# A change to a kernel

A Trainium2 kernel in raw Bass. Each change is traced through the code before it is run; then its result is given, and at the end why.

## The inputs

From the reference program:

~~~python
D_MODEL = 1024
BATCH = 1
SEQ = 1024
DEPTH = 1
N_META = 16
EPS = 1e-6
MLA_HEADS = 8
Q_LORA_RANK = 384
KV_LORA_RANK = 256
QK_NOPE_DIM = 128
QK_ROPE_DIM = 64
V_HEAD_DIM = 128
MLA_WIDTH = MLA_HEADS * V_HEAD_DIM
ROPE_THETA = 10000.0
Q_BLOCK = 128
HGRN_KEY_DIM = 128
HGRN_HEADS = D_MODEL // HGRN_KEY_DIM
HGRN_VAL_DIM = D_MODEL // HGRN_HEADS
HGRN_K_WIDTH = HGRN_HEADS * HGRN_KEY_DIM
HGRN_V_WIDTH = HGRN_HEADS * HGRN_VAL_DIM
CHUNK = 64
SUB_CHUNK = 16
N_SUB = CHUNK // SUB_CHUNK
HGRN_PAD = CHUNK - N_META
D_FF = -(-8 * D_MODEL // (3 * 256)) * 256
IN_SIZES = [Q_LORA_RANK, KV_LORA_RANK, QK_ROPE_DIM,
            HGRN_K_WIDTH, HGRN_K_WIDTH, HGRN_K_WIDTH, HGRN_V_WIDTH, HGRN_V_WIDTH,
            D_MODEL, D_MODEL]
IN_WIDTH = int(sum(IN_SIZES))
IN_SPLIT = [int(v) for v in np.cumsum(IN_SIZES)[:-1]]
kernel_name = "hybrid_mla_hgrn2_gated_encoder"
_drawn_inputs = setup_inputs
def setup_inputs(seed: int = 0) -> dict:
    key = jax.random.key(seed)
    ks = jax.random.split(key, 20)
    f32 = jnp.float32
    nrm = lambda k, shape, fan_in: jax.random.normal(k, shape, f32) * fan_in ** -0.5
    gain = lambda k, shape: 1.0 + 0.02 * jax.random.normal(k, shape, f32)
    return {
        "x": jax.random.normal(ks[0], (BATCH, SEQ, D_MODEL), f32),
        "meta_tokens": jax.random.normal(ks[1], (N_META, D_MODEL), f32),
        "g_mix_pre": gain(ks[2], (DEPTH, D_MODEL)),
        "w_in": nrm(ks[3], (DEPTH, D_MODEL, IN_WIDTH), D_MODEL),
        "g_cq": gain(ks[4], (DEPTH, Q_LORA_RANK)),
        "g_ckv": gain(ks[5], (DEPTH, KV_LORA_RANK)),
        "w_uq": nrm(ks[6], (DEPTH, Q_LORA_RANK, MLA_HEADS * (QK_NOPE_DIM + QK_ROPE_DIM)), Q_LORA_RANK),
        "w_ukv": nrm(ks[7], (DEPTH, KV_LORA_RANK, MLA_HEADS * (QK_NOPE_DIM + V_HEAD_DIM)), KV_LORA_RANK),
        "lb_logits": 0.1 * jax.random.normal(ks[8], (DEPTH + 1, 2, HGRN_K_WIDTH), f32),
        "g_hgrn": gain(ks[9], (DEPTH, HGRN_VAL_DIM)),
        "w_o": nrm(ks[10], (DEPTH, D_MODEL, D_MODEL), D_MODEL),
        "g_mix_post": gain(ks[11], (DEPTH, D_MODEL)),
        "g_ffn_pre": gain(ks[12], (DEPTH, D_MODEL)),
        "w_gate": nrm(ks[13], (DEPTH, D_MODEL, D_FF), D_MODEL),
        "w_up": nrm(ks[14], (DEPTH, D_MODEL, D_FF), D_MODEL),
        "w_down": nrm(ks[15], (DEPTH, D_FF, D_MODEL), D_FF),
        "g_ffn_post": gain(ks[16], (DEPTH, D_MODEL)),
    }
def setup_inputs(seed=0):
    import zlib
    import numpy as np
    out = dict(_drawn_inputs(seed))
    spreads = {}
    factors = {'meta_tokens': 2.798,
     'g_cq': 8.0,
     'g_ckv': 8.0,
     'lb_logits': 22.475,
     'g_hgrn': 25.128,
     'g_mix_post': 3.428,
     'g_ffn_pre': 3.474,
     'g_ffn_post': 17.473}
    for name, (base, spread) in spreads.items():
        noise = np.random.default_rng([zlib.crc32(name.encode()), seed]).standard_normal(out[name].shape)
        drawn = base * np.exp(spread * noise) if base else spread * noise
        out[name] = __import__('jax').numpy.asarray(drawn.astype(out[name].dtype))
    for name, factor in factors.items():
        out[name] = (out[name] * factor).astype(out[name].dtype)
    return out
~~~

## The kernel

This version passes the check below. Parts that the changes do not touch are left out, as marked.

~~~python
from contextlib import ExitStack
import numpy as np
import concourse.bass as bass
from concourse import mybir
F32 = mybir.dt.float32
F32R = mybir.dt.float32r
U32 = mybir.dt.uint32
ACT = mybir.ActivationFunctionType
ALU = mybir.AluOpType
AX = mybir.AxisListType
P = 128
D = 1024
SEQ = 1024
META = 16
# ... lines 15 to 32 left out
TT = SEQ // P
# ... lines 34 to 37 left out
    def __init__(self, base, j=None, step=1):
        self.base, self.j, self.step = base, j, step
    def count(self, per, k, lag=0):
# ... lines 41 to 46 left out
        self.sem, self.per = sem, per
    def wait(self, eng, at, k, lag=0):
        n = at.count(self.per, k, lag)
        if at.j is None and n <= 0:
            return
        assert at.j is not None or n > 0
        eng.wait_ge(self.sem, n)
# ... lines 54 to 63 left out
        self.hi, self.lo = (sb(f"w_{n}", [P, 2 * KT * P], F32R) for n in ("hi", "lo"))
# ... lines 65 to 76 left out
def normalize_and_values(nc, t, hn_hi, hn_lo, weights):
    with ExitStack() as c:
        def sb(name, shape, dt=F32):
            return c.enter_context(nc.sbuf_tensor(name, shape, dt))
# ... lines 81 to 94 left out
        bank = [c.enter_context(nc.psum_tensor(f"n_bank{i}", [P, HALF], F32)) for i in range(BANKS)]
        sum_bank = c.enter_context(nc.psum_tensor("n_sums", [P, HALF], F32))
        sem = t.sem
# ... lines 98 to 120 left out
        with nc.Block() as block:
            @block.sync
            def _(sp):
# ... lines 124 to 142 left out
                for n, (part, tile) in enumerate(units):
                    rows = P if tile < TT else META
                    sp.wait_ge(v_copied, n + 1)
                    sp.dma_start(t.d_v[0:rows, tile, part * QUARTER:(part + 1) * QUARTER],
                                 stage[n % 2][0:rows, :]).then_inc(v_out[n % 2], 16)
# ... lines 148 to 153 left out
            def _(act):
# ... lines 155 to 162 left out
                def split_first(i):
                    act.wait_ge(vw_first[i], 16)
                    act.copy(vw_hi[0][:, PIECE[i], :], vw_raw[0][:, PIECE[i], :]).then_inc(vw_hi_done, 1)
                def split(part):
# ... lines 167 to 169 left out
                    act.copy(vw_hi[part % 2], vw_raw[part % 2]).then_inc(vw_hi_done, 1)
# ... lines 171 to 176 left out
                def evict(n):
                    part, tile = units[n]
                    rows = P if tile < TT else META
# ... lines 180 to 182 left out
                    if part < 2:
                        act.activation(stage[n % 2][0:rows, :], place(n)[0:rows, :], ACT.Copy,
                                       scale=token_rs[0:rows, 2 * tile:2 * tile + 1]).then_inc(v_copied, 1)
                    else:
                        act.copy(stage[n % 2][0:rows, :], place(n)[0:rows, :]).then_inc(v_copied, 1)
                def pad():
                    act.copy(meta_hi[:, :, 0:META], hn_hi[:, :, SEQ:L].bitcast(F32)).then_inc(padded, 1)
                    act.copy(meta_lo[:, :, 0:META], hn_lo[:, :, SEQ:L].bitcast(F32)).then_inc(padded, 1)
                def normed_hi(tile):
                    act.wait_ge(scaled, tile + 1)
                    act.copy(hn_hi[:, :, tokens(tile)], X[:, :, tokens(tile)]).then_inc(hn_hi_done, 1)
# ... lines 194 to 215 left out
                for n, (part, tile) in enumerate(units):
# ... lines 217 to 235 left out
                    if (part, tile) == (3, 2):
                        act.wait_ge(v_done, UNITS * 3)
                        for i in range(2):
                            act.wait_ge(block_in[i].sem, 16)
                            act.copy(block_hi[i], block_raw[i]).then_inc(block_hi_done.sem, 1)
            @block.vector
            def _(dve):
# ... lines 243 to 253 left out
                def weight_lo_first(i):
                    dve.wait_ge(vw_hi_done, i + 1)
                    dve.tensor_tensor(vw_lo[0][:, PIECE[i], :], vw_raw[0][:, PIECE[i], :],
                                      vw_hi[0][:, PIECE[i], :].bitcast(F32), ALU.subtract).then_inc(vw_lo_done, 1)
# ... lines 258 to 268 left out
                dve.tensor_tensor(logits[:, 0, :], logits[:, 0, :], logits[:, 1, :],
                                  ALU.subtract).then_inc(lb_diff, 1)
# ... lines 271 to 289 left out
            def _(pool):
# ... lines 291 to 295 left out
                pool.memset(meta_hi[:, :, META:].bitcast(F32), 0.0).then_inc(padded, 1)
                pool.memset(meta_lo[:, :, META:].bitcast(F32), 0.0).then_inc(padded, 1)
# ... lines 298 to 305 left out
            def _(pe):
# ... lines 307 to 312 left out
                def token_sums():
                    pe.wait_ge(consts_in, 16)
                    pe.wait_ge(added, KT - 1)
                    for tile in range(UNITS):
                        rows = P if tile < TT else META
# ... lines 318 to 362 left out
        self.after = [sum(len(x) for x in chunks[:s + 1]) for s in range(6)]
# ... lines 364 to 393 left out
def hgrn_heads(nc, t, hn_hi, hn_lo, weights):
    with ExitStack() as c:
        def sb(name, shape, dt=F32):
            return c.enter_context(nc.sbuf_tensor(name, shape, dt))
# ... lines 398 to 408 left out
        values = t.values_h
# ... lines 410 to 415 left out
        bank = [c.enter_context(nc.psum_tensor(f"h_bank{i}", [P, HALF], F32)) for i in range(8)]
        ends_bank, in_bank, o_bank, u_bank = bank[4:8]
        def signal(name, per):
            return Signal(t.sem(name), per)
        proj_done, proj_copied = signal("proj_done", N_PROJ), signal("proj_copied", N_PROJ)
        v_in = signal("v_in", 32)
# ... lines 422 to 452 left out
        with nc.Block() as block:
            @block.sync
            def _(sp):
# ... lines 456 to 460 left out
                def both(p, h):
                    for s in range(6):
                        if more(p, s + 1):
                            load(p, s + 1)
                        if h is not None and s == 1:
                            if h.j is not None or h.base:
                                store_r(h, 1, lag=1)
                            o_done.wait(sp, h, 2, lag=1)
                            hi = h.index()
                            if h.j is None and h.base == 0:
                                for out in t.v_out:
                                    sp.wait_ge(out, 16 * 2 * (TT + 1))
                            sp.dma_start(values[:, 0:TT, :], t.d_v[:, 0:TT, bass.ts(hi, P)]).then_inc(v_in.sem, 16)
                            sp.dma_start(values[0:META, TT, :],
                                         t.d_v[0:META, TT, bass.ts(hi, P)]).then_inc(v_in.sem, 16)
# ... lines 476 to 479 left out
                def store_r(h, g, lag=0):
                    r_done.wait(sp, h, 2 * g + 2, lag)
# ... lines 482 to 495 left out
            def _(act):
                def sigmoids(h, _):
                    proj_copied.wait(act, h, N_PROJ)
                    q_done.wait(act, h, 1, lag=1)
                    kept.wait(act, h, 4, lag=1)
                    r_done.wait(act, h, 4, lag=1)
# ... lines 502 to 505 left out
                    for dd, n in ((FWD, "ff"), (BWD, "fb")):
                        sig_done.wait(act, h, dd + 1)
                        hh = h.index() + dd * HEADS
                        act.activation(sub[dd][:], raw[n][:], ACT.Ln, bias=t.lb[:, bass.ds(hh, 1)],
                                       scale=t.omlb[:, bass.ds(hh, 1)]).then_inc(g_done.sem, 1)
# ... lines 511 to 515 left out
                def ends_copy(h, i):
                    ends_turned.wait(act, h, i + 1)
                    if i == 0:
                        act.copy(ends_meta_t[:], ends_bank[0:META, 0:P]).then_inc(ends_copied.sem, 1)
# ... lines 520 to 531 left out
                def norm_square(h, g):
# ... lines 533 to 535 left out
                    else:
                        r_done.wait(act, h, 4, lag=1)
                    act.activation(square[:], o_bank[:], ACT.Square).then_inc(o_squared.sem, 1)
# ... lines 539 to 544 left out
                def weight_hi(p, s):
                    w_in[s % 2].wait(act, p, 16 * (s // 2 + 1))
                    proj_done.wait(act, p, projections(p).after[s - 2] if s >= 2 else 0)
                    act.copy(w_hi[s % 2][:], w_raw[s % 2][:]).then_inc(w_hi_done.sem, 1)
# ... lines 549 to 582 left out
            def _(dve):
                def keys(h, dd):
                    sig_done.wait(dve, h, dd + 1)
                    hh = h.index() + dd * HEADS
                    dve.tensor_scalar(key[dd][:], raw["ff" if dd == FWD else "fb"][:], t.momlb[:, bass.ds(hh, 1)],
                                      t.omlb[:, bass.ds(hh, 1)], ALU.mult, ALU.add).then_inc(key_done.sem, 1)
# ... lines 589 to 603 left out
                def ends_subtract(h, dd):
                    sums_done.wait(dve, h, dd + 1)
                    in_done.wait(dve, h, 3 + dd, lag=1)
                    o_done.wait(dve, h, 2, lag=1)
# ... lines 608 to 612 left out
                    dve.tensor_tensor(ends[dd][:, 0:SEQ].rearrange("p (c l) -> p c l", c=NCH),
                                      edge.to_broadcast([P, NCH, CH]), b, ALU.subtract).then_inc(ends_dif.sem, 1)
# ... lines 615 to 656 left out
                def states(h, i):
                    u_done.wait(dve, h, i + 1)
                    o_done.wait(dve, h, 2, lag=1)
# ... lines 660 to 677 left out
                def keep(h, i):
                    dd, g = GROUPS[i]
                    if g == 0:
                        o_done.wait(dve, h, 2, lag=1)
# ... lines 682 to 699 left out
                def output(h, g):
# ... lines 701 to 703 left out
                    else:
                        r_out.wait(dve, h, 32, lag=1)
                    dve.tensor_tensor(r[:], o_bank[:], rs[:], ALU.mult).then_inc(r_done.sem, 1)
# ... lines 707 to 711 left out
                def weight_lo(p, s):
                    w_hi_done.wait(dve, p, s + 1)
                    dve.tensor_tensor(w_lo[s % 2][:], w_raw[s % 2][:], w_hi[s % 2][:].bitcast(F32),
                                      ALU.subtract).then_inc(w_lo_done.sem, 1)
# ... lines 716 to 727 left out
            def _(pe):
                def turn(h, i):
                    if i == 0:
                        ends_done.wait(pe, h, 1)
                        ends_copied.wait(pe, h, 5, lag=1)
# ... lines 733 to 743 left out
                def updates(h, i):
                    ends_copied.wait(pe, h, i + 1)
                    if i == 0:
                        v_in.wait(pe, h, 32)
                        rs_done.wait(pe, h, 4, lag=1)
# ... lines 749 to 758 left out
                def inside(h, i):
# ... lines 760 to 763 left out
                    else:
                        kept.wait(pe, h, 4, lag=1)
# ... lines 766 to 780 left out
                def outputs(h, g):
# ... lines 782 to 785 left out
                    else:
                        r_done.wait(pe, h, 3, lag=1)
# ... lines 788 to 800 left out
                def project(p, h, s):
                    made = projections(p)
                    w_lo_done.wait(pe, p, s + 1)
                    for i, (a, w) in enumerate(made.chunks[s]):
# ... lines 805 to 808 left out
                        else:
                            last_use = max(x for x in range(N_PROJ) if OF_HEAD.banks[x] == made.banks[e])
                            proj_copied.wait(pe, p, last_use + 1, lag=1)
# ... lines 812 to 841 left out
class Latents:
    def __init__(self, t, weights, memory, semaphores):
        def sb(name, shape, dt=F32):
            return memory.enter_context(t.nc.sbuf_tensor(name, shape, dt))
        def signal(name, per):
            return Signal(semaphores.enter_context(t.nc.semaphore(name)), per)
# ... lines 848 to 858 left out
def latents(nc, t, lat):
    with ExitStack() as c:
        def sb(name, shape, dt=F32):
            return c.enter_context(nc.sbuf_tensor(name, shape, dt))
# ... lines 863 to 867 left out
        TILES = [("ckv", 0), ("ckv", 1), ("cq", 0), ("cq", 1), ("cq", 2)]
# ... lines 869 to 873 left out
        hi, lo = ({n: lat.parts[n, x] for n in ("ckv", "cq")} for x in ("hi", "lo"))
        turned = sb("kr_turned", [P, L])
        bank = [c.enter_context(nc.psum_tensor(f"l_bank{i}", [P, HALF], F32)) for i in range(8)]
        sum_banks = {"cq": bank[3:5], "ckv": bank[5:8]}
        sem = t.sem
        w_in, table_in = [sem(f"lw_in{i}") for i in range(2)], sem("table_in")
        w_hi_done, w_lo_done = sem("lw_hi_done"), sem("lw_lo_done")
        squared = {x: sem(f"squared_{x[0]}{x[1]}") for x in TILES}
# ... lines 882 to 889 left out
        with nc.Block() as block:
            @block.sync
            def _(sp):
# ... lines 893 to 896 left out
                for n, (half, tile) in enumerate(units):
                    rows = P if tile < TT else META
                    sp.wait_ge(v_copied, n + 1)
                    sp.dma_start(t.d_mv[0:rows, tile, half * HALF:(half + 1) * HALF],
                                 stage[n % STAGES][0:rows, :]).then_inc(v_out[n % STAGES], 16)
            @block.gpsimd
            def _(pool):
                for part in (hi["ckv"], lo["ckv"]):
                    pool.memset(part[:, :, L:].bitcast(F32), 0.0).then_inc(padded, 1)
                for b in range(2):
                    pool.wait_ge(w_hi_done, b + 1)
                    pool.tensor_tensor(w_lo[b][:], w_raw[b][:], w_hi[b][:].bitcast(F32),
                                       ALU.subtract).then_inc(w_lo_done, 1)
                pool.wait_ge(aw_hi_done.sem, 1)
                pool.tensor_tensor(aw_lo[:], aw_raw[:], aw_hi[:].bitcast(F32), ALU.subtract
                                   ).then_inc(aw_lo_done.sem, 1)
            @block.scalar
            def _(act):
                def weight_hi(b):
                    act.wait_ge(w_in[b], 16)
                    act.copy(w_hi[b][:], w_raw[b][:]).then_inc(w_hi_done, 1)
# ... lines 918 to 928 left out
                def value_copy(u):
                    rows = P if units[u][1] < TT else META
# ... lines 931 to 933 left out
                    act.copy(stage[u % STAGES][0:rows, :], bank[5 + u % 3][0:rows, :]).then_inc(v_copied, 1)
                for x in TILES:
# ... lines 936 to 944 left out
                for u in range(len(units)):
# ... lines 946 to 950 left out
                    if u == 6:
                        for x, (a, w) in enumerate(KEYS):
                            act.wait_ge(folded, x + 1)
                            act.copy(lat.kr[:, key_at(a, w)], bank[x][:, 0:w]).then_inc(hi_done["kr"], 1)
                    if u == 8:
                        act.wait_ge(aw_in.sem, 16)
                        act.copy(aw_hi[:], aw_raw[:]).then_inc(aw_hi_done.sem, 1)
            @block.vector
            def _(dve):
# ... lines 960 to 963 left out
                for n, tiles in (("ckv", KVT), ("cq", QT)):
# ... lines 965 to 967 left out
                    for i in range(tiles):
                        dve.wait_ge(hi_done[n], i + 1)
                        dve.wait_ge(scaled[n], i + 1)
                        dve.scalar_tensor_tensor(out=lo[n][:, i, 0:width[n]], in0=raw[n, i], scalar=t.gain(n, i),
                                                 in1=hi[n][:, i, 0:width[n]].bitcast(F32), op0=ALU.mult,
                                                 op1=ALU.subtract).then_inc(lo_done[n], 1)
                for x, (a, w) in enumerate(KEYS):
                    dve.wait_ge(hi_done["kr"], x + 1)
                    low = slice(P - ROPE, P)
                    dve.tensor_tensor(lat.kr[low, key_at(a, w)], bank[x][low, 0:w],
                                      lat.kr[low, key_at(a, w)].bitcast(F32), ALU.subtract).then_inc(lo_done["kr"], 1)
            @block.tensor
            def _(pe):
# ... lines 981 to 994 left out
                for u, (half, tile) in enumerate(units):
# ... lines 996 to 999 left out
                    cols = slice(tile * P, (tile + 1) * P)
# ... lines 1001 to 1004 left out
def attention_heads(nc, t, weights, lat, used):
    with ExitStack() as c:
        def sb(name, shape, dt=F32):
            return c.enter_context(nc.sbuf_tensor(name, shape, dt))
        rec = [sb(f"rec{i}", [P, HALF]) for i in range(2)]
        mixed_second = sb("mixed_second", [P, HALF])
        both_parts = ("hi", "lo")
        cq, ckv = ({x: lat.parts[n, x] for x in both_parts} for n in ("cq", "ckv"))
# ... lines 1013 to 1015 left out
        q_nope = {(x, i): sb(f"q_nope_{x}{i}", [P, HALF], F32R) for x in both_parts for i in range(2)}
        gate, *rope_parts = weights.halves_of_second()
        q_rope = {(x, i): rope_parts[n][i] for n, x in enumerate(both_parts) for i in range(2)}
        q_turned = sb("q_turned", [P, HALF])
# ... lines 1020 to 1028 stand in the diff
        turned_lo = [sb(f"prob_lo{i}", [P, HALF], F32R) for i in range(RING)]
        top, top_tail, shift = ([sb(f"{n}{i}", [P, QS]) for i in range(2)] for n in ("top", "top_tail", "shift"))
        sums, sums_tail, inv = ([sb(f"{n}{i}", [P, QS]) for i in range(2)] for n in ("sums", "sums_tail", "inv"))
        minus_scale = sb("minus_scale", [P, 1])
        def mixed(h, i):
            return mixed_second[:].unsqueeze(1) if i else lat.mixed_first[:, bass.ds(h.index(), 1), :]
        s_bank = [c.enter_context(nc.psum_tensor(f"a_scores{i}", [P, 2 * HALF], F32)) for i in range(2)]
        bank = [c.enter_context(nc.psum_tensor(f"a_bank{i}", [P, HALF], F32)) for i in range(4)]
        tail_bank, turn_bank, o_bank = bank[0], bank[1:3], bank[3]
# ... lines 1038 to 1041 left out
            PIECES.append((f"rope{i}", QT, QT, cq, i * HALF, HALF, second))
        NP_ = len(PIECES)
        OF_SEGMENT = (range(5), range(5, 7))
        BY_ACT = [i for i, piece in enumerate(PIECES) if not piece[0].startswith("rope")]
# ... lines 1046 to 1052 stand in the diff
        head_done, s_done = signal("s_head_done", 2 * QS), signal("s_done", 2 * QS)
        top_done, shift_done = signal("top_done", 4 * QS), signal("shift_done", 2 * QS)
        exp_done, sum_done, inv_done, p_done = (signal(n, 2 * QS) for n in ("exp_done", "sum_done", "inv_done",
                                                                            "p_done"))
        turn_done, p_hi, p_lo, pv_done = (signal(n, 2 * TILES) for n in ("turn_done", "p_hi", "p_lo", "pv_done"))
        gated, mix_done = signal("gated", 2), signal("mix_done", 2)
        gate_in = [signal(f"gate_in{i}", 32) for i in range(2)]
        mixed_out = signal("mixed_out", 16)
# ... lines 1061 to 1072 left out
        with nc.Block() as block:
            @block.sync
            def _(sp):
                for s in used:
                    sp.sem_clear(s)
                def both(p, h):
# ... lines 1079 to 1092 stand in the diff
                            mix_done.wait(sp, h, i + 1, lag=1)
                            cols = slice(i * HALF, (i + 1) * HALF)
                            sp.dma_start(gate[i][:], dram_head(t.d_ga, hh)[:, cols]).then_inc(gate_in[i].sem, 16)
                            sp.dma_start(rec[i][:], dram_head(t.d_r, hh)[:, cols]).then_inc(gate_in[i].sem, 16)
# ... lines 1097 to 1105 left out
            def _(pool):
                pool.memset(minus_scale[:], -SM_SCALE).then_inc(cleared, 1)
                pool.wait_ge(cleared, 1)
                pool.memset(v_raw[:, TT, :], 0.0).then_inc(cleared, 1)
# ... lines 1110 to 1113 left out
                def weights(at, k):
                    w_hi_done.wait(pool, at, k)
                    pool.tensor_tensor(w_lo[:], w_raw[:], w_hi[:].bitcast(F32), ALU.subtract
                                       ).then_inc(w_lo_done.sem, 1)
# ... lines 1118 to 1125 stand in the diff
                            if which == 0:
                                values(p)
                            else:
# ... lines 1129 to 1137 left out
            def _(act):
                def weights(at, k):
                    w_in.wait(act, at, 16 * k)
                    piece_done.wait(act, at, NP_ * (k - 1))
                    act.copy(w_hi[:], w_raw[:]).then_inc(w_hi_done.sem, 1)
                def piece(p, i):
                    name, _, _, _, a, w, src = PIECES[i]
                    if name == "k":
                        par = p.base % 2
                        piece_done.wait(act, p, i + 1)
                        s_done.wait(act, p, 0, lag=1)
                        act.copy(k_nope["hi", par][:, key_at(a, w)], src[:, 0:w]).then_inc(piece_hi.sem, 1)
                        return
                    half = int(name[-1])
                    s_done.wait(act, p, (half + 1) * QS, lag=1)
                    piece_done.wait(act, p, i + 1)
                    act.copy(q_nope["hi", half][:], src).then_inc(piece_hi.sem, 1)
                def fold_high(p, half):
                    fold_done.wait(act, p, half + 1)
# ... lines 1157 to 1163 stand in the diff
                    x, i = nxt
                    e = i * QS + j
                    shift_done.wait(act, x, e + 1)
                    turn_done.wait(act, x, (i + 1) * TILES, lag=1)
# ... lines 1168 to 1171 left out
                                   accum_out=sums_tail[i][:, j:j + 1]).then_inc(exp_done.sem, 1)
                def high(cur, k):
                    h, i = cur
# ... lines 1175 to 1181 stand in the diff
                        piece_done.wait(act, At(HEADS - 1), NP_)
                    mix_done.wait(act, At(k), 1)
                    act.copy(lat.mixed_parts["hi"][:, k, :], lat.mixed_first[:, k, :]).then_inc(first_hi, 1)
                def segment(cur, nxt, p, which):
                    last = p is None
                    if p is not None:
                        for i in OF_SEGMENT[which]:
# ... lines 1189 to 1193 left out
                    if p is not None:
                        fold_high(p, which)
                    for j in range(QS):
                        if cur is not None:
                            high(cur, 2 * j + 2)
                            if 2 * j + 3 < TILES:
# ... lines 1200 to 1202 left out
                        if j == 1 and p is not None:
                            if which == 0:
                                values(p)
                            else:
                                weights(p, 2)
                        if last:
                            split_high(which * QS + j)
                def begin(p):
                    for i in BY_ACT:
                        piece(p, i)
                    values(p)
# ... lines 1214 to 1218 left out
                def both(p, h):
# ... lines 1220 to 1222 left out
                    for which, (cur, nxt) in enumerate(segments(p, h)):
                        segment(cur, nxt, p, which)
                iterations(act, both)
            @block.vector
            def _(dve):
                def piece(p, i):
# ... lines 1229 to 1231 left out
                    if name == "k":
                        par = p.base % 2
                        dve.tensor_tensor(k_nope["lo", par][:, key_at(a, w)], src[:, 0:w],
                                          k_nope["hi", par][:, key_at(a, w)].bitcast(F32),
                                          ALU.subtract).then_inc(piece_read.sem, 1)
                        return
                    half = int(name[-1])
                    if name.startswith("nope"):
                        dve.tensor_tensor(q_nope["lo", half][:], src, q_nope["hi", half][:].bitcast(F32),
                                          ALU.subtract).then_inc(piece_read.sem, 1)
# ... lines 1242 to 1245 left out
                                          ALU.mult).then_inc(piece_read.sem, 1)
                def fold_low(p, half):
                    fold_hi.wait(dve, p, half + 1)
# ... lines 1249 to 1254 stand in the diff
                    head_done.wait(dve, x, e + 1)
                    dve.tensor_reduce(top[i][:, j:j + 1], s_bank[j % 2][:, 0:HEAD], AX.X, ALU.max
                                      ).then_inc(top_done.sem, 1)
                def find_shift(nxt, j):
                    x, i = nxt
                    e = i * QS + j
                    col = slice(j, j + 1)
# ... lines 1262 to 1268 left out
                def normalize(nxt, j):
                    x, i = nxt
                    e = i * QS + j
                    col = slice(j, j + 1)
# ... lines 1273 to 1276 left out
                    dve.reciprocal(inv[i][:, col], inv[i][:, col]).then_inc(inv_done.sem, 1)
                    inv_done.wait(dve, x, e + 1)
                    dve.tensor_scalar(prob[i][:, j, :], prob[i][:, j, :], inv[i][:, col], None, ALU.mult
                                      ).then_inc(p_done.sem, 1)
# ... lines 1281 to 1288 stand in the diff
                    dve.tensor_tensor(lat.mixed_parts["lo"][:, k, :], lat.mixed_first[:, k, :],
                                      lat.mixed_parts["hi"][:, k, :].bitcast(F32), ALU.subtract).then_inc(first_lo, 1)
                def segment(cur, nxt, p, which):
                    last = p is None
                    if p is not None:
                        for i in OF_SEGMENT[which]:
# ... lines 1295 to 1298 left out
                    if p is not None:
                        fold_low(p, which)
                    for j in range(QS):
# ... lines 1302 to 1306 left out
                            find_shift(nxt, j)
                        if cur is not None and 2 * j + 3 < TILES:
                            low(cur, 2 * j + 3)
                        if nxt is not None and j:
# ... lines 1311 to 1316 stand in the diff
                        h, i = cur
                        pv_done.wait(dve, h, (i + 1) * TILES)
                        gate_in[i].wait(dve, h, 32)
                        if i:
                            mixed_out.wait(dve, h, 16, lag=1)
                        dve.tensor_tensor(mixed(h, i), o_bank[:].unsqueeze(1), gate[i][:].unsqueeze(1), ALU.mult
                                          ).then_inc(gated.sem, 1)
                dve.wait_ge(cleared, 4)
                def begin(p):
# ... lines 1326 to 1329 left out
                    fold_low(p, 1)
                    for j in range(QS):
                        find_top((p, 0), j)
                        find_shift((p, 0), j)
# ... lines 1334 to 1339 stand in the diff
                        return
                    for which, (cur, nxt) in enumerate(segments(p, h)):
                        segment(cur, nxt, p, which)
                iterations(dve, both)
            @block.tensor
            def _(pe):
                def project(p, i):
                    _, first_w, n, of, a, w, out = PIECES[i]
                    if i == 0:
                        w_lo_done.wait(pe, p, 1)
                        exp_done.wait(pe, p, QS - 1, lag=1)
                    elif i == 2:
                        exp_done.wait(pe, p, QS, lag=1)
# ... lines 1353 to 1356 left out
                    elif i == 5:
                        exp_done.wait(pe, p, 2 * QS - 1, lag=1)
# ... lines 1359 to 1365 left out
                def fold(p, half, cur):
# ... lines 1367 to 1371 left out
                    pe.matmul(o_bank[:], t.const("fold"), q_turned[:], start=True, stop=True
                              ).then_inc(fold_done.sem, 1)
                def nope_terms(nxt, j, out, a, w):
                    x, i = nxt
                    par = x.base % 2
                    qs = slice(j * P, (j + 1) * P)
                    for n, (q, k) in enumerate((("hi", "hi"), ("hi", "lo"), ("lo", "hi"))):
                        pe.matmul(out, q_nope[q, i][:, qs], k_nope[k, par][:, key_at(a, w)], start=(n == 0), stop=False)
                def rope_terms(nxt, j, out, a, w):
                    x, i = nxt
                    qs = slice(j * P, (j + 1) * P)
# ... lines 1383 to 1408 left out
                def turn(cur, k):
                    h, i = cur
                    p_lo.wait(pe, h, i * TILES + k - 1)
                    a = k * P if k < TT else LAST
                    for j in range(QS):
                        if k == 0:
                            p_done.wait(pe, h, i * QS + j + 1)
                        last = pe.transpose(turn_bank[k % 2][:, j * P:(j + 1) * P], prob[i][:, j, a:a + P],
                                            t.const("ident"))
                    last.then_inc(turn_done.sem, 1)
                def multiply(cur, k, p=None):
                    h, i = cur
                    par = h.base % 2
                    if k == 0:
                        v_lo_done.wait(pe, h, 1)
                        gated.wait(pe, h, i)
# ... lines 1425 to 1433 stand in the diff
                            project(p, i)
                    if cur is not None:
                        turn(cur, 0)
                        turn(cur, 1)
                    if p is not None:
                        fold(p, which, cur)
                    for j in range(QS):
# ... lines 1441 to 1447 left out
                        if cur is not None:
                            if 2 * j + 3 < TILES:
                                turn(cur, 2 * j + 3)
                            multiply(cur, 2 * j + 1)
                    if cur is not None:
                        multiply(cur, TILES - 1)
# ... lines 1454 to 1470 left out
                def both(p, h):
# ... lines 1472 to 1474 left out
                    for which, (cur, nxt) in enumerate(segments(p, h)):
                        segment(cur, nxt, p, which)
                iterations(pe, both)
    return mixed_out.sem, mixed_second, rec[1]
def output_and_ffn(nc, t, weights, mixed_first, mixed_out, last_mixed, last_rec):
    with ExitStack() as c:
        def sb(name, shape, dt=F32):
            return c.enter_context(nc.sbuf_tensor(name, shape, dt))
# ... lines 1483 to 1486 left out
        DIRECT = 4
# ... lines 1488 to 1497 left out
        in_first = {x: sb(f"ffn_in0_{x}", [P, KT, HALF], F32R) for x in ("hi", "lo")}
# ... lines 1499 to 1505 left out
        in_second = {x: sb(f"ffn_in1_{x}", [P, KT, HALF], F32R) for x in ("hi", "lo")}
# ... lines 1507 to 1510 left out
        t_parts = {x: sb(f"t_{x}", [P, 4, MP_, HALF], F32R) for x in ("hi", "lo")}
        bank = [c.enter_context(nc.psum_tensor(f"f_bank{i}", [P, HALF], F32)) for i in range(8)]
# ... lines 1513 to 1520 left out
        K1, K2 = slice(0, MP_), slice(MP_, KT)
# ... lines 1522 to 1556 left out
        sem = t.sem
# ... lines 1558 to 1560 left out
        TILES = 2 * DIRECT
# ... lines 1562 to 1609 left out
        with nc.Block() as block:
            @block.sync
            def _(sp):
# ... lines 1613 to 1642 left out
                def load_hidden(s, g):
                    if s == 0:
                        if g in (1, 2):
                            sp.wait_ge(w_used, 2 * TILES)
# ... lines 1647 to 1748 left out
            def _(pool):
# ... lines 1750 to 1760 left out
                def weight_lo(b):
                    pool.wait_ge(w_hi_done, b)
                    pool.tensor_tensor(w_lo[b % 2][:], w_raw[b % 2][:], w_hi[b % 2][:].bitcast(F32),
                                       ALU.subtract).then_inc(w_lo_done, 1)
# ... lines 1765 to 1780 left out
            def _(act):
                def weight_hi(b):
# ... lines 1783 to 1789 left out
                    act.copy(w_hi[b % 2][:], w_raw[b % 2][:]).then_inc(w_hi_done, 1)
# ... lines 1791 to 1801 left out
                def mixed_hi(k):
                    act.wait_ge(m_in[k // MP_], 16)
                    act.copy(in_second["hi"][:, k, :], mixed_raw[:, k, :]).then_inc(m_hi, 1)
                def projected(b):
                    s, m = b // KT, b % KT
                    act.wait_ge(o_done, b + 1)
                    act.copy(h[s][:, m, :], bank[b % 2][:]).then_inc(o_copied, 1)
# ... lines 1809 to 1819 left out
                def normed_hi(s, m):
                    act.wait_ge(n_done, KT * s + m + 1)
                    act.copy(ffn_in[s]["hi"][:, m, :], n[s][:, m, :]).then_inc(n_hi, 1)
# ... lines 1823 to 1826 left out
                def t_hi(count, i):
# ... lines 1828 to 1830 left out
                    act.copy(t_parts["hi"][:, i], t_raw[i]).then_inc(t_hi_done, 1)
                def product_hi(mat, i):
# ... lines 1833 to 1839 left out
                    act.copy(set_hi[:, i], product_source(mat, i)).then_inc(set_hi_done, 1)
                def copy_first(mat):
# ... lines 1842 to 1844 left out
                    act.copy(p1[:], bank_of(mat, 0)[:]).then_inc(p1_copied, 1)
# ... lines 1846 to 1853 left out
                def hidden_hi(s, f):
# ... lines 1855 to 1863 left out
                    elif before in LAST_OF_BLOCK:
                        act.wait_ge(w_used, 2 * TILES + 3 * (KT - 1) + before // KT + 1)
                    else:
                        act.wait_ge(hid_free, before + 1 - before // KT)
                    act.copy(hidden("hi", s, f), hidden_raw(s, f)).then_inc(hid_hi, 1)
                def result(s, m):
                    e = s * KT + m
                    act.wait_ge(w_used, 2 * TILES + 3 * e + 3)
                    if e < 2 * KT - 1:
                        act.copy(y[s][:, m, :], y_bank[m % 2][:]).then_inc(y_copied, 1)
# ... lines 1874 to 1876 left out
                    if e == 2 * KT - 1:
                        act.copy(y[s][:, m, :], y_bank[m % 2][:]).then_inc(y_copied, 1)
                def copy_last(i):
                    act.wait_ge(in_bank, i + 1)
                    act.copy(y[1][:, BY_PE[i], :], result_banks[i][:]).then_inc(last_added["act"], 1)
# ... lines 1882 to 2014 left out
            def _(dve):
                def mixed_lo(k):
                    dve.wait_ge(m_hi, k + 1)
                    dve.tensor_tensor(in_second["lo"][:, k, :], mixed_raw[:, k, :], in_second["hi"][:, k, :].bitcast(F32),
                                      ALU.subtract).then_inc(m_lo, 1)
# ... lines 2020 to 2033 left out
                def normed_lo(s, m):
                    dve.wait_ge(n_hi, KT * s + m + 1)
                    dve.tensor_tensor(ffn_in[s]["lo"][:, m, :], n[s][:, m, :], ffn_in[s]["hi"][:, m, :].bitcast(F32),
                                      ALU.subtract).then_inc(n_lo, 1)
# ... lines 2038 to 2042 left out
                def weight_lo_out(b):
                    dve.wait_ge(w_hi_done, b)
                    dve.tensor_tensor(w_lo[b % 2][:], w_raw[b % 2][:], w_hi[b % 2][:].bitcast(F32),
                                      ALU.subtract).then_inc(w_lo_done, 1)
# ... lines 2047 to 2055 left out
                def make_t(count, out, a, b):
                    if count > 1:
                        dve.wait_ge(t_made, count - 1)
                    dve.tensor_tensor(out, a, b, ALU.subtract).then_inc(t_made, 1)
                def t_lo(count, i):
                    dve.wait_ge(t_hi_done, count)
                    dve.tensor_tensor(t_parts["lo"][:, i], t_raw[i], t_parts["hi"][:, i].bitcast(F32), ALU.subtract
                                      ).then_inc(t_lo_done, 1)
                def combine(mat):
# ... lines 2065 to 2071 left out
                    dve.tensor_tensor(s2, s1, a11, ALU.subtract).then_inc(combined, 1)
                    dve.tensor_tensor(s3, a11, a21, ALU.subtract).then_inc(combined, 1)
                    dve.wait_ge(combined, 4 * mat + 2)
                    dve.tensor_tensor(s4, a12, s2, ALU.subtract).then_inc(combined, 1)
# ... lines 2076 to 2084 left out
                    dve.tensor_tensor(hidden("lo", s, f), hidden_raw(s, f), hidden("hi", s, f).bitcast(F32), ALU.subtract
                                      ).then_inc(hid_lo, 1)
                def weight_lo_down(b):
# ... lines 2088 to 2090 left out
                    dve.tensor_tensor(w_lo[b % 2][:], w_raw[b % 2][:], w_hi[b % 2][:].bitcast(F32),
                                      ALU.subtract).then_inc(w_lo_done, 1)
# ... lines 2093 to 2207 left out
                for mat in range(MATS - 1):
# ... lines 2209 to 2219 left out
                    if mat == 0:
                        dve.wait_ge(prod_out, 16 * TILES)
# ... lines 2222 to 2283 left out
            def _(pe):
# ... lines 2285 to 2321 left out
                def multiply(mat, i):
                    pe.wait_ge(set_lo_done, PRODUCTS * mat + i + 1)
                    if mat == 0:
                        if i == 0:
                            pe.wait_ge(h_rs, 4)
                        elif i >= 4:
                            pe.wait_ge(prod_done if i == 5 else silu_done, TILES - (i < 6))
# ... lines 2329 to 2434 left out
def bass_hybrid_encoder_layer(nc, d, out):
    with ExitStack() as ctx:
# ... lines 2437 to 2439 left out
        t.d_v = nc.dram_tensor("values", (P, TT + 1, D), F32, kind="Internal").ap()
        t.d_mv = nc.dram_tensor("attention_values", (P, TT + 1, D), F32, kind="Internal").ap()
# ... lines 2442 to 2454 left out
        with nc.sbuf_tensor("raw", [P, RAW], F32) as raw:
            t.raw = raw
            with nc.sbuf_tensor("hn_hi", [P, KT, LP], F32R) as hi, nc.sbuf_tensor("hn_lo", [P, KT, LP], F32R) as lo, \
# ... lines 2458 to 2507 left out
        np.full((P, 1), EPS, np.float32)], axis=1)
# ... lines 2509 to 2521 left out
~~~

## The check

Each version is built for the chip and then run in the instruction-level simulator with its race detector on. The run must end, and the outputs must be finite and agree with the reference within bounds. A version can fail by a data race, a semaphore race, a deadlock, NaN or inf, wrong values, a read of memory that it has not written, or a refusal by the build. The simulator fills memory that was never written with NaN and refuses most reads of bytes that still belong to an earlier tile.

## Change 1, to the kernel above

~~~diff
--- before.py
+++ after.py
@@ -1020,9 +1020,12 @@
         k_nope = {(x, i): sb(f"k_nope_{x}{i}", [P, LP], F32R) for x in both_parts for i in range(2)}
         TILES, QS = TT + 1, HALF // P
         LAST = L - P
-        META_AT = P - META
+        STACK = 2 * META
+        LOW_VALUES, LOW_KEYS, TURNED = (slice(n * STACK, (n + 1) * STACK) for n in (1, 2, 3))
+        THREE = [slice(rows.stop - META, rows.stop) for rows in (LOW_VALUES, LOW_KEYS, TURNED)]
         v_raw = t.raw[:, QS * L:QS * L + TILES * P].rearrange("p (k m) -> p k m", k=TILES)
-        v = {(x, i): sb(f"v_{x}{i}", [P, TILES, P], F32R) for x in both_parts for i in range(2)}
+        v = {(x, i): sb(f"v_{x}{i}", [P, TILES if x == "hi" else TT, P], F32R) for x in both_parts for i in range(2)}
+        sb("after_values", [P, 2 * P])
         prob = [t.raw[:, 0:QS * L].rearrange("p (j k) -> p j k", j=QS), sb("prob1", [P, QS, L])]
         RING = 3
         turned_hi = [sb(f"prob_hi{i}", [P, HALF], F32R) for i in range(RING)]
@@ -1046,7 +1049,8 @@
         def signal(name, per):
             return Signal(t.sem(name), per)
         cleared = t.sem("attention_cleared")
-        v_in, v_hi_done, v_lo_done = signal("av_in", 32), signal("av_hi_done", 1), signal("av_lo_done", 1)
+        v_in, v_hi_done, v_lo_done = signal("av_in", 64), signal("av_hi_done", 1), signal("av_lo_done", 1)
+        v_meta_lo = signal("av_meta_lo_done", 1)
         piece_done, piece_hi, piece_read = (signal("a_piece", NP_), signal("a_piece_hi", len(BY_ACT)),
                                             signal("a_read", NP_))
         fold_done, fold_hi, fold_lo = signal("fold_done", 2), signal("fold_hi", 2), signal("fold_lo", 2)
@@ -1079,14 +1083,16 @@
                     if p is not None:
                         v_hi_done.wait(sp, p, 1, lag=1)
                         v_lo_done.wait(sp, p, 1, lag=1)
+                        v_meta_lo.wait(sp, p, 1, lag=1)
                         if p.j is None and p.base == 0:
                             sp.wait_ge(cleared, 4)
                             for n, out in enumerate(lat.values_out):
                                 sp.wait_ge(out, 16 * len(range(n, 2 * (TT + 1), STAGES)))
                         hp = p.index()
                         sp.dma_start(v_raw[:, 0:TT, :], t.d_mv[:, 0:TT, bass.ts(hp, P)]).then_inc(v_in.sem, 16)
-                        sp.dma_start(v_raw[META_AT:P, TT, :],
-                                     t.d_mv[0:META, TT, bass.ts(hp, P)]).then_inc(v_in.sem, 16)
+                        for rows in THREE:
+                            sp.dma_start(v_raw[rows, TT, :],
+                                         t.d_mv[0:META, TT, bass.ts(hp, P)]).then_inc(v_in.sem, 16)
                     if h is not None:
                         hh = h.index()
                         for i in range(2):
@@ -1118,8 +1124,8 @@
                 def values(p):
                     par = p.base % 2
                     v_hi_done.wait(pool, p, 1)
-                    pool.tensor_tensor(v["lo", par][:], v_raw, v["hi", par][:].bitcast(F32), ALU.subtract
-                                       ).then_inc(v_lo_done.sem, 1)
+                    pool.tensor_tensor(v["lo", par][:], v_raw[:, 0:TT, :], v["hi", par][:, 0:TT, :].bitcast(F32),
+                                       ALU.subtract).then_inc(v_lo_done.sem, 1)
                 def both(p, h):
                     for which, (cur, nxt) in enumerate(segments(p, h)):
                         if p is not None:
@@ -1157,7 +1163,7 @@
                     act.copy(q_rope["hi", half][:], o_bank[:]).then_inc(fold_hi.sem, 1)
                 def values(p):
                     par = p.base % 2
-                    v_in.wait(act, p, 32)
+                    v_in.wait(act, p, 64)
                     pv_done.wait(act, p, 0, lag=1)
                     act.copy(v["hi", par][:], v_raw).then_inc(v_hi_done.sem, 1)
                 def softmax(nxt, j):
@@ -1175,7 +1181,10 @@
                     e = i * TILES + k
                     turn_done.wait(act, h, e + 1)
                     pv_done.wait(act, h, e + 1 - RING)
-                    act.copy(turned_hi[k % RING][:], turn_bank[k % 2][:]).then_inc(p_hi.sem, 1)
+                    last = act.copy(turned_hi[k % RING][:], turn_bank[k % 2][:])
+                    if k == TT:
+                        last = act.copy(turned_hi[k % RING][LOW_VALUES, :], turn_bank[k % 2][TURNED, :])
+                    last.then_inc(p_hi.sem, 1)
                 act.preload_act_table_set("natural_log_exp_and_others")
                 def split_high(k):
                     if k == 0:
@@ -1249,6 +1258,11 @@
                     dve.tensor_tensor(q_rope["lo", half][0:ROPE, :], o_bank[0:ROPE, :],
                                       q_rope["hi", half][0:ROPE, :].bitcast(F32), ALU.subtract
                                       ).then_inc(fold_lo.sem, 1)
+                def values(p):
+                    hi = v["hi", p.base % 2][LOW_VALUES, TT, :]
+                    v_hi_done.wait(dve, p, 1)
+                    dve.tensor_tensor(hi, v_raw[LOW_VALUES, TT, :], hi.bitcast(F32), ALU.subtract
+                                      ).then_inc(v_meta_lo.sem, 1)
                 def find_top(nxt, j):
                     x, i = nxt
                     e = i * QS + j
@@ -1281,8 +1295,12 @@
                 def low(cur, k):
                     h, i = cur
                     p_hi.wait(dve, h, i * TILES + k + 1)
-                    dve.tensor_tensor(turned_lo[k % RING][:], turn_bank[k % 2][:],
-                                      turned_hi[k % RING][:].bitcast(F32), ALU.subtract
+                    hi = turned_hi[k % RING]
+                    if k == TT:
+                        dve.tensor_tensor(hi[LOW_KEYS, :], turn_bank[k % 2][TURNED, :],
+                                          hi[TURNED, :].bitcast(F32), ALU.subtract).then_inc(p_lo.sem, 1)
+                        return
+                    dve.tensor_tensor(turned_lo[k % RING][:], turn_bank[k % 2][:], hi[:].bitcast(F32), ALU.subtract
                                       ).then_inc(p_lo.sem, 1)
                 def split_low(k):
                     dve.wait_ge(first_hi, k + 1)
@@ -1311,6 +1329,8 @@
                             normalize(nxt, j - 1)
                         if nxt is not None and j == QS - 1:
                             normalize(nxt, j)
+                        if j == 2 and which == 0 and p is not None:
+                            values(p)
                         if last:
                             split_low(which * QS + j)
                     if cur is not None:
@@ -1334,6 +1354,7 @@
                         if j:
                             normalize((p, 0), j - 1)
                     normalize((p, 0), QS - 1)
+                    values(p)
                 def both(p, h):
                     if h is None:
                         begin(p)
@@ -1425,9 +1446,13 @@
                         if p is not None:
                             fold_lo.wait(pe, p, i + 1)
                     p_lo.wait(pe, h, i * TILES + k + 1)
+                    if k == TT:
+                        v_meta_lo.wait(pe, h, 1)
+                        pe.matmul(o_bank[:], v["hi", par][:, k, :], turned_hi[k % RING][:], start=False, stop=True
+                                  ).then_inc(pv_done.sem, 1)
+                        return
                     three(pe, o_bank[:], v["hi", par][:, k, :], v["lo", par][:, k, :],
-                          turned_hi[k % RING][:], turned_lo[k % RING][:], k == 0,
-                          k == TILES - 1).then_inc(pv_done.sem, 1)
+                          turned_hi[k % RING][:], turned_lo[k % RING][:], k == 0, False).then_inc(pv_done.sem, 1)
                 def segment(cur, nxt, p, which):
                     if p is not None:
                         for i in OF_SEGMENT[which]:
~~~

### Trace

1. Inventory, in diff order.
 - Constants: `META_AT` goes. `STACK` = 32, `LOW_VALUES` = 32:64, `LOW_KEYS` = 64:96, `TURNED` = 96:128, `THREE` = 48:64, 80:96, 112:128.
 - `v["lo", i]` shrinks from 9 to 8 tiles; `after_values` `[P, 2 * P]` is added.
 - `v_in` becomes 64 per head; `v_meta_lo` is new, 1 per head.
 - SP: a new lagged wait on `v_meta_lo`; three meta loads instead of one.
 - Pool `values`: tiles 0 to 7 only.
 - ACT `values`: waits for 64. ACT `high`: a second copy at k == TT, with the increment on the last copy.
 - DVE: new `values`; `low` has a branch for k == TT; two calls of `values`.
 - PE `multiply`: one matmul for k == TT, and `three` never stops.

2. Space. The two low tensors lose 128 floats each per partition, 1024 bytes together; `after_values` takes 256 floats, 1024 bytes. Growth is zero. Nothing printed reads `after_values`, so its unwritten bytes stay unread.

3. Does the stacked arithmetic give the same sum? `LAST` = 1040 - 128 = 912, so the transposed last tile holds keys 912 to 1039, with the meta keys on rows 112:128. `v_raw[:, TT, :]` is zeroed by Pool, then the meta values land on 48:64, 80:96 and 112:128.
 After ACT, `v["hi"]` holds high values on all three. DVE replaces 32:64 by raw minus high: 32:48 becomes 0 and 48:64 the low values.
 In the probabilities, the second copy puts rows 96:128 on 32:64, so 48:64 are high meta probabilities. DVE puts the low parts on 64:96, so 80:96 are low meta probabilities.
 The products are low value by high probability, high value by low probability, and high by high. Rows 0:48, 64:80 and 96:112 of v are zero against finite written probabilities, so keys 912 to 1023 are not counted twice. The three terms match what `three` formed.

4. Who writes every row before its first read? Rows 0:128 of `turned_hi` come from the full copy; 32:64 and 64:96 are replaced. `v["hi"]` tile 8 comes whole from ACT. `v["lo"]` tile 8 no longer exists, and its only printed users are the Pool subtraction, which writes it, now 0:TT, and `three` with k below 8, which reads it. No index leaves the tensor.

5. Semaphore totals. The loads give 16 + 3 × 16 = 64, matching `v_in` per 64 and `v_in.wait(act, p, 64)`. An intermediate value cannot satisfy the wait, since all four loads are needed. The next head's loads follow the lagged `v_hi_done`, which follows that wait, so two heads' loads never mix. `v_meta_lo` has one incrementing engine and one increment per head: once at the end of `begin`, once in segment 0 at j = 2.

6. Can `v_raw` be overwritten too soon? Readers are ACT (`v_hi_done`), Pool (`v_lo_done`) and DVE (`v_meta_lo`). SP waits for all three with lag 1 before loading head p. The first head skips the lagged waits and takes `cleared` 4 instead, so the Pool memset precedes the loads. Ordered.

7. Can ACT rewrite `v["hi", par]` while something still uses it? For p = 2, `pv_done.wait(act, p, 0, lag=1)` asks for all products of head 0, the previous user of par 0. Those include the k = 8 product, which waited for `v_meta_lo` of head 0, and earlier ones behind `v_lo_done`. So DVE's in-place write and Pool's read are both past. Pool reads tiles 0 to 7 while DVE writes tile 8: disjoint.

8. Does the new DVE wait close a cycle? In segment 0 DVE waits at j = 2 for `v_hi_done`. ACT raises it at j = 1, after loads that SP issues at the start of its `both`, gated by the previous head's signals only. ACT at j = 1 needs nothing DVE does after j = 2. In `begin`, ACT runs `values(p)` straight after its pieces, while DVE calls it last. PE's wait at k = 8 falls one iteration later than the DVE call. No cycle; with p None, neither SP nor DVE does anything for a new head.

9. Operand legality. ACT copies 32 partitions from PSUM 96 to SBUF 32. DVE `low` has in0 in PSUM and in1 in SBUF, both at 96, output at 64. The Trainium skill page on VectorE allows this: one PSUM tensor input, and the hang needs two SBUF inputs in different quadrants. DVE `values` has both SBUF inputs at partition 32. In place with identical addresses, each element reads itself.

10. PSUM and the ring. ACT finishes both reads of `turn_bank[0]` before `p_hi`; DVE reads after `p_hi`; PE's next transposition into that bank waits for `p_lo` of tile k - 2. The bank is never shared at once. Slot 8 % 3 = 2 of `turned_hi` is reused by ACT only after `pv_done` at e + 1 - 3. The last product has `start=False, stop=True` and increments `pv_done` once, so 9 per half is kept; k = 0 still starts the group.

11. The two ACT copies: the first writes rows 0:128 with no increment; the second rewrites 32:64 and increments `p_hi`. Does DVE reading rows 96:128, written by the first, have an order? The skill's PSUM page calls ScalarE's queue strict FIFO and says engine-attached updates fire on completion. The second copy reads PSUM only, not anything the first wrote, so the stale read-after-write measured on VectorE does not apply. What remains is a write after a write on one engine with nothing between. FIFO orders the issue; the skill does not say explicitly that overlapping ACT writes land in order. The printed `exp_done` has 2 * QS per head, although both `sums` and `sums_tail` exist for each j; the lines before its increment are left out, so no firm comparison can be made.

12. Weighing. Arithmetic, counts, buffer reuse and operands all close. The riskiest new access is the second ACT copy over rows 32:64 right after the full copy; `last.then_inc(p_hi.sem, 1)` on the later instruction of one strict FIFO engine is the line that closes it for DVE and PE. If anything is reported it would be a data race there. The forecast is a pass.

Verdict before the run: it passes the check (chance of passing: 71 in 100).

### Result

The version failed with a data race.

~~~text
RaceCondition: Single-core race (core 0)
WRITE(prob_hi2) without proper synchronization with prior op WRITE(prob_hi2) which is Activation instruction #649, but this WRITE is only synchronized with Activation instructions through #645.
Prior Instruction I-5502 : ACT TensorCopy wait:S[pv_done]>=6 out=[dt.float32r@prob_hi2_set:[[512, 128], [1, 512]]] in=[dt.float32@a_bank1_set:[[512, 128], [1, 512]]] 
Current Instruction I-5503 : ACT TensorCopy out=[dt.float32r@prob_hi2_set+16384:[[512, 32], [1, 512]]] in=[dt.float32@a_bank1_set+49152:[[512, 32], [1, 512]]]  update:S[p_hi]++1
~~~

## Trying a fix

Steps 11 and 12 located it but trusted FIFO. I-5502 is `high`'s full copy at k == TT; I-5503 is the copy whose +16384 = 32 × 512 starts `LOW_VALUES`. ACT is synchronized through #645, not #649. Disjoint row copies remove the overlap without another semaphore.

~~~diff
--- before.py
+++ after.py
@@ -1182,8 +1182,10 @@
                     turn_done.wait(act, h, e + 1)
                     pv_done.wait(act, h, e + 1 - RING)
-                    last = act.copy(turned_hi[k % RING][:], turn_bank[k % 2][:])
                     if k == TT:
-                        last = act.copy(turned_hi[k % RING][LOW_VALUES, :], turn_bank[k % 2][TURNED, :])
-                    last.then_inc(p_hi.sem, 1)
+                        for rows in (slice(0, STACK), TURNED):
+                            act.copy(turned_hi[k % RING][rows, :], turn_bank[k % 2][rows, :])
+                        act.copy(turned_hi[k % RING][LOW_VALUES, :], turn_bank[k % 2][TURNED, :]).then_inc(p_hi.sem, 1)
+                        return
+                    act.copy(turned_hi[k % RING][:], turn_bank[k % 2][:]).then_inc(p_hi.sem, 1)
                 act.preload_act_table_set("natural_log_exp_and_others")
                 def split_high(k):
~~~

The ACT copies write rows 0:32, 96:128 and 32:64 once each, and DVE alone writes 64:96 before PE reads, so no row stays unwritten and no writes overlap. The `p_hi` total stays one per tile, and no space or semaphore is added. DVE's read of 96:128 rests on the last copy's increment covering the earlier ACT copies, as "through #645" suggests. A second fault behind this one remains possible. Chance of passing: 84 in 100.

The patched version passed the check.

The run confirms that three ACT copies on disjoint rows, with `p_hi` raised on the last one only, satisfy the check; the patched version was not run on a chip. The patch cures the fault: no two ACT copies for the tile write the same byte. The stacked tile is kept whole, at the price of one more ACT instruction for each meta tile. The printed lines show no other place with this slip.

## Why change 1 failed

The rule comes from the message: a later ACT write to bytes that ACT has written must be synchronized with the earlier write, and issue order does not count. It is not a rule for every engine: the three matmuls of `nope_terms` write one `out` in a row with no wait between them, and the kernel that has them passes. Before the change, `high` wrote each slot with one copy that carried its own `p_hi` increment, and the next copy into that slot waited on `pv_done`.

Chip harm is unclear: the Trainium skill's PSUM page calls ScalarE's queue strict FIFO, while the VectorE page measures stale same-engine reads after writes, which is not this case. A reversed landing (not run) would leave the probabilities of keys 960 to 975 on rows 48:64 in place of the meta keys'.

The trace in hindsight. Step 11 reached the exact pair, and step 12 let `last.then_inc(p_hi.sem, 1)` close it "for DVE and PE". That increment orders later consumers. It orders nothing between the two copies, and the first copy carries no increment that ACT could wait for. Strict FIFO, an order of issue as step 11 itself says, was assumed to satisfy the race detector.

Printed code pointed the other way. DVE signals `inv_done` on `dve.reciprocal(inv[i][:, col], inv[i][:, col])` and then executes `inv_done.wait(dve, x, e + 1)` before its own next instruction uses `inv`. `combine` likewise waits on `combined` before reading `s2`, which DVE itself wrote. The kernel thus waits on its own engine for dependent accesses.

Step 10's "ACT finishes both reads of `turn_bank[0]` before `p_hi`" is not the fault: the patched version reads that bank with three copies, increments `p_hi` only on the last, and passed. The reason that step 10 gives for the bank's next transposition falls short, though its conclusion holds. After tile 8 that is tile 0 of the next half, whose `p_lo.wait(pe, h, i * TILES + k - 1)` counts only through tile 7. The order comes from `multiply` at k == TT, which stands earlier on PE and waits for `p_lo` of tile 8.

To carry over. When a change adds a second write to bytes that the same engine has written, on an engine such as ACT where issue order does not count, look for a wait between the two that covers the first write's completion, directly or through another engine, or make the writes disjoint; an increment on the later one orders only its consumers.
